# A change to a kernel

A Trainium2 kernel in raw Bass. Each change is traced through the code before it is run; then its result is given, and at the end why.

## The inputs

From the reference program:

~~~python
D_MODEL = 1024
BATCH = 1
SEQ = 256
DEPTH = 2
N_MIXERS = 2
N_A_LAYERS = (DEPTH + 1) // 2
N_B_LAYERS = DEPTH // 2
EPS = 1e-6
D_FF = ((8 * D_MODEL // 3 + 127) // 128) * 128
A_DK = 128
A_DV = 128
A_HEADS = D_MODEL // A_DK
A_CONV = 4
A_CHUNK = 64
B_HD = 64
B_HEADS = D_MODEL // B_HD
B_KV_HEADS = 4
B_WINDOW = 128
B_BLOCK = 128
DEPTH_2 = 1
HEAD_DIM = 64
ATTN_Q_HEADS = D_MODEL // (2 * HEAD_DIM)
ATTN_KV_HEADS = ATTN_Q_HEADS // 4
ATTN_GROUP = ATTN_Q_HEADS // ATTN_KV_HEADS
ATTN_WIDTH = ATTN_Q_HEADS * HEAD_DIM
KV_WIDTH = ATTN_KV_HEADS * HEAD_DIM
WINDOW = 128
BLOCK = 128
ROPE_THETA = 500000.0
ROT_DIM = HEAD_DIM // 4
RWKV_HEADS = D_MODEL // (2 * HEAD_DIM)
RWKV_WIDTH = RWKV_HEADS * HEAD_DIM
DECAY_RANK = 64
ICLR_RANK = 64
GATE_RANK = 128
N_BRANCH = 2
D_FF_2 = 4 * D_MODEL
PLE_DIM = 256
NORM_EPS = 1e-6
GN_EPS = 64e-5
O_Q = 0
O_K = O_Q + ATTN_WIDTH
O_V = O_K + KV_WIDTH
O_RWKV = O_V + KV_WIDTH
O_GATE = O_RWKV + RWKV_COLS
_drawn_inputs = setup_inputs
def setup_inputs(seed=0):
    out = dict(first_inputs(seed))
    for name, value in second_inputs(seed + 1).items():
        if name != "x":
            out[name + "_2"] = value
    return out
def setup_inputs(seed=0):
    import zlib
    import numpy as np
    out = dict(_drawn_inputs(seed))
    spreads = {}
    factors = {'ffn1_norm': 3.741,
     'ffn2_norm': 4.946,
     'a_out_norm': 4.998,
     'b_sinks': 8.577,
     'q_norm_2': 8.0,
     'k_norm_2': 8.0,
     'sink_2': 8.0,
     'w2_2': 4.435,
     'k_k_2': 4.038,
     'k_a_2': 3.266,
     'lnx_w_2': 3.857,
     'lnx_b_2': 8.0,
     'norm_ple_2': 26.328,
     'b_b_in': 6.519,
     'b_b_out': 6.877}
    for name, (base, spread) in spreads.items():
        noise = np.random.default_rng([zlib.crc32(name.encode()), seed]).standard_normal(out[name].shape)
        drawn = base * np.exp(spread * noise) if base else spread * noise
        out[name] = __import__('jax').numpy.asarray(drawn.astype(out[name].dtype))
    for name, factor in factors.items():
        out[name] = (out[name] * factor).astype(out[name].dtype)
    return out
~~~

## The kernel

This version passes the check below. Parts that the changes do not touch are left out, as marked.

~~~python
import numpy as np
import concourse.bass as bass
from concourse import mybir
F32 = mybir.dt.float32
F32R = mybir.dt.float32r
U32 = mybir.dt.uint32
ALU = mybir.AluOpType
ACT = mybir.ActivationFunctionType
AX = mybir.AxisListType
P = 128
T = 256
NB = T // P
D = 1024
# ... lines 14 to 26 left out
ZT = 14
CONST_PARTS = [
    ("ident", P), ("ones", P), ("ones_head", P), ("upto", P), ("rotate", P), ("swap", P), ("cos", T), ("sin", T),
# ... lines 30 to 40 left out
def constants():
# ... lines 42 to 46 left out
    c["ones_head"] = p // 64 == f // 64
# ... lines 48 to 105 left out
PIECE_OF, FILL_OF, COUNT_OF = {}, {}, {}
_p = _f = 0
for _name, _kind, _n in JOBS:
    PIECE_OF[_name], FILL_OF[_name], COUNT_OF[_name] = _p, _f, _n
# ... lines 110 to 116 left out
    def take(self, name, shape, dt=F32):
        n = 1
        for x in shape[1:]:
            n *= x
        n *= 1 if dt == mybir.dt.uint8 else 4
        t = self.nc.alloc_sbuf_tensor_at(name, list(shape), dt, offset=self.at)
        self.at += -(-n // 32) * 32
        assert self.at <= self.end, (name, self.at, self.end)
        return t
# ... lines 126 to 149 left out
def build(nc, A, out, stop=None):
# ... lines 151 to 200 left out
    ones_head = constant("ones_head")
    eps_col = cst[:, CONST_AT["tiny"][0]:CONST_AT["tiny"][0] + 1]
    one_col = cst[:, CONST_AT["tiny"][0] + 3:CONST_AT["tiny"][0] + 4]
    D_ps = nc.alloc_psum_tensor("dense_ps", [P, 4, 512], F32)
    M_ps = nc.alloc_psum_tensor("mixer_ps", [P, 4, 512], F32)
# ... lines 206 to 215 left out
    piece_used = sem("piece_used")
    half_filled = sem("half_filled")
    dense_drained = sem("dense_drained")
# ... lines 219 to 262 left out
    for j in ("gu0", "gu1", "gu2", "gu3", "ff1"):
        chunk_of[j] = n_chunks
        n_chunks += COUNT_OF[j]
# ... lines 266 to 277 left out
    def fill_before(stage):
        return FILL_OF[BEFORE[stage]] if stage in BEFORE else None
    def h_before(stage):
        return 4 * (NORM[stage] - (NORM[stage] > NORM["hybrid"]))
    def wait_half(eng, job, e):
        if e == 0:
            eng.wait_ge(half_filled, wide_jobs.index(job) + 1)
        else:
            eng.wait_ge(piece_used, PIECE_OF[job] + pieces_of[job])
# ... lines 287 to 334 left out
    a_kk, a_kq, a_att, a_lt, a_init, a_silu = (sem(f"a_{n}") for n in ("kk", "kq", "att", "lt", "init", "silu"))
# ... lines 336 to 352 left out
    def inverse_pe(pe, nt_of, x, xt, y, ready, batch, last, beside=lambda lv: None):
# ... lines 354 to 388 left out
    def inverse_act(act, y, batch, beside=lambda lv: None):
        beside(0)
        for lv in range(1, LEVELS):
            for half in range(2):
                act.wait_ge(y_mm, 14 * batch + 2 * lv + half + 1)
                act.activation(y[:, 4 * half:4 * half + 4, :], banks(half, 1), ACT.Copy).then_inc(y_kept, 1)
            beside(lv)
    def inverse_dve(dve, nt_of, x, xt, batch, last, beside=lambda lv: None):
# ... lines 397 to 425 left out
    def mixer_a_pe(pe, run_narrow, wide):
# ... lines 427 to 509 left out
        def beside_input(c, kt):
            if (c, kt) == (2, 7):
                gate_logits()
            if (c, kt) == (3, 7):
                gate_turned()
            if (c, kt) == (5, 7):
# ... lines 516 to 520 left out
            if (c, kt) == (7, 3):
                gate_sums()
                gate_rows(0)
            if (c, kt) == (7, 7):
# ... lines 525 to 528 left out
        pe.wait_ge(dense_drained, 2 + FILL_OF["a_in"] + COUNT_OF["a_in"])
# ... lines 530 to 589 left out
    def mixer_a_act(act, link, narrow, splits):
        f0 = FILL_OF["a_in"]
# ... lines 592 to 598 left out
        def conv(c):
            for i in range(4):
                ps = D_ps[:, 2 * ((f0 + c) % 2) + i // 2, T * (i % 2):T * (i % 2) + T]
                w = cols[:, P + ROWS_B["a_w_conv"][0] + 72 + i + 4 * c:P + ROWS_B["a_w_conv"][0] + 73 + i + 4 * c]
                last = act.activation(qkv[:, 4 * c + i, :], ps, ACT.Copy, scale=w)
# ... lines 604 to 606 left out
            if c == 2:
                act.wait_ge(ba_done, 1)
                act.activation(ba_fm[:, :], M_ps[0:16, 0, 0:T], ACT.Copy).then_inc(ba_kept, 1)
# ... lines 610 to 620 left out
        def roots(g, which):
            act.wait_ge(a_ln, 2 * g + which + 1)
            act.activation(squares_at(g, which), squares_at(g, which), ACT.Exp,
                           scale=-0.5).then_inc(a_rs, 1)
        def decays(g):
            act.wait_ge(a_dsub, g + 1)
            act.activation(dec_t[:, :, :], dec_t[:, :, :], ACT.Exp).then_inc(a_dexp, 1)
        def row_decays(g):
# ... lines 629 to 631 left out
            act.activation(e_row[:, :, :], banks(2, 2).rearrange("p (h b) i -> p b h i", b=2)[:, 1],
                           ACT.Exp).then_inc(a_erow, 1)
        def z(c):
            act.activation(z_gate[:, 4 * c:4 * c + 4, :], D_ps[:, 2 * ((f0 + c) % 2):2 * ((f0 + c) % 2) + 2, :]
                           .rearrange("p a (k t) -> p (a k) t", t=T), ACT.Copy).then_inc(dense_drained, 1)
            if c == 0:
# ... lines 638 to 641 left out
                act.activation(gates[:, G_CUM, :], M_ps[:, 0, 0:16], ACT.Copy)
                act.activation(gates[:, NEG_EG, :], M_ps[:, 0, 0:16], ACT.Exp).then_inc(a_gate[4], 1)
                roots(0, 1)
        def state_kept(g):
            act.wait_ge(a_s, g + 1)
            act.activation(state[:, :, :], banks((3, 1)[g], 1), ACT.Copy).then_inc(a_state, 1)
# ... lines 648 to 652 left out
        def output_root(g):
# ... lines 654 to 657 left out
            act.activation(r2, M_ps[:, (2, 0)[g]:(4, 2)[g], :].rearrange("p a t -> p (a t)"), ACT.Ln, bias=eps_col,
                           scale=1.0 / P).then_inc(a_oln, 1)
            act.wait_ge(a_oln, g + 1)
            act.activation(r2, r2, ACT.Exp, scale=-0.5).then_inc(a_ors, 1)
        act.preload_act_table(ACT.Silu)
# ... lines 663 to 667 left out
        act.activation(gates[:, E_ABS, :], gates[:, X_ABS, :], ACT.Exp, scale=-1.0)
        act.activation(gates[:, E_B, :], gates[:, E_B, :], ACT.Exp, scale=-1.0)
        link(act.activation(small[:, 0:8], bcast[:, 0:8], ACT.Exp))
# ... lines 671 to 673 left out
        act.activation(gates[:, K_DECAY, :], gates[:, K_DECAY, :], ACT.Exp).then_inc(a_gate[6], 1)
# ... lines 675 to 677 left out
        def beside_first(lv):
            if lv == 0:
                act.wait_ge(piece_used, PIECE_OF["a_in"] + 2 * COUNT_OF["a_in"])
# ... lines 681 to 704 left out
        act.preload_act_table(ACT.Silu)
        act.wait_ge(dense_drained, 2 + f0 + COUNT_OF["a_in"])
# ... lines 707 to 713 left out
    def mixer_a_pool(pool):
# ... lines 715 to 717 left out
        pool.wait_ge(piece_used, PIECE_OF["a_out"])
        pool.tensor_copy(SET_A[1]["inv"][:, :, :], over_mid(ident, 8))
        pool.tensor_copy(SET_A[1]["inv_t"][:, :, :], over_mid(ident, 8)).then_inc(a_init, 1)
    def mixer_a_dve(dve, link, narrow, splits, split_act):
        f0 = FILL_OF["a_in"]
# ... lines 723 to 843 left out
        def beside_first(lv):
# ... lines 845 to 855 left out
            if lv == 6:
                query_norm(1)
                dve.wait_ge(piece_used, PIECE_OF["a_out"])
# ... lines 859 to 924 left out
    def att_masks_kept(act, masks):
        act.activation(masks["ident"][:, :], ident, ACT.Copy)
        for i, name in enumerate(masks["names"]):
            last = act.activation(masks["band"][:, i, :], constant(name), ACT.Copy)
        last.then_inc(att_mask, 1)
    def att_act_steps(act, groups, small_, buf, base, places):
        score_at, turn_at, _ = places
        def weights(n):
            act.wait_ge(att_max, base + n + 1)
            nk = groups[n]["keys"]
            for t in range(4):
                act.activation(buf["score"][:, n % 2, t, 0:nk],
                               score_at(n)[:, t // 2, T * (t % 2):T * (t % 2) + nk], ACT.Exp,
                               bias=small_[:, n, 1, t:t + 1], scale=0.125, accum_out=small_[:, n, 3, t:t + 1])
            act.activation(small_[:, n, 2, :], small_[:, n, 2, :], ACT.Exp).then_inc(att_exp, 1)
        def turned_kept(n):
            act.wait_ge(att_turned, base + n + 1)
            keep = slice(0, groups[n]["keys"] // P)
            act.activation(buf["p_t"][:, n % 2, :, keep, :],
                           turn_at(n).rearrange("p b (t k q) -> p (b t) k q", t=2, k=NB)[:, :, keep, :],
                           ACT.Copy).then_inc(att_ptkept, 1)
# ... lines 946 to 998 left out
    def mixer_b_pe(pe, run_narrow, wide):
# ... lines 1000 to 1011 left out
        def beside_input(c, kt):
            if (c, kt) == (1, 2):
                pe.wait_ge(b_qkv, 1)
                keys_turned(0)
            if (c, kt) == (1, 3):
# ... lines 1017 to 1019 left out
            if (c, kt) == (1, 6):
                scores(1)
                turned_(0)
            if (c, kt) == (2, 0):
                values(0)
            if (c, kt) == (2, 2):
# ... lines 1026 to 1028 left out
            if (c, kt) == (2, 3):
                values(1)
                keys_turned(1)
            if (c, kt) == (2, 4):
# ... lines 1033 to 1035 left out
            if (c, kt) == (2, 6):
# ... lines 1037 to 1053 left out
    def mixer_b_act(act, link, narrow, splits):
# ... lines 1055 to 1066 left out
        act.wait_ge(dense_drained, 2 + FILL_OF["b_in"] + 3)
# ... lines 1068 to 1078 left out
    def mixer_b_dve(dve, link, narrow, splits, split_act, before_norm, by_rms):
        f0, p0 = FILL_OF["b_in"], PIECE_OF["b_in"]
        top, shares, kept = att_dve_steps(dve, link, groups_b, small_b, buf_b, ao_hi_b, ao_lo_b, split_act, 0, places_c())
        def drained(c):
            dve.wait_ge(piece_used, p0 + 2 * c + 2)
            ps = D_ps[:, 2 * ((f0 + c) % 2):2 * ((f0 + c) % 2) + 2, :].rearrange("p a (k t) -> p (a k) t", t=T)
            dve.tensor_tensor(qkv_b[:, 4 * c:4 * c + 4, :], ps, by_rms(4), ALU.mult).then_inc(dense_drained, 1)
# ... lines 1086 to 1094 left out
        drained(0)
# ... lines 1096 to 1101 left out
        drained(1)
# ... lines 1103 to 1113 left out
        drained(2)
# ... lines 1115 to 1125 left out
        f0 = FILL_OF["b_out"]
# ... lines 1127 to 1139 left out
    zs = m.take("zs", [P, ZT, T])
    gg = m.take("gg", [P, 4, T])
# ... lines 1142 to 1150 left out
    small_r = m.take("small_r", [P, 64])
# ... lines 1152 to 1156 left out
    g2w = m.take("g2w", [P, 4 * P])
# ... lines 1158 to 1170 left out
    w_sys = m.take("w_sys", [P, 4, P])
    u_tok = m.take("u_tok", [P, 2, 2, P])
    s_bd = m.take("s_bd", [P, 2, P])
    bn1 = m.take("bn1", [P, T])
    m = Map(nc, h_at, arena)
    gram = m.take("gram", [P, 8, 4 * P])
    m = Map(nc, base + 2 * PIECE * 4, raw_at)
    assert PIECE_OF["up_attn"] % SLOTS == 0
    x_raw = m.take("x_raw", [P, 8, P])
    xt_raw = m.take("xt_raw", [P, 8, P])
    ar_raw = m.take("ar_raw", [P, 2, NB, 2, P])
    m = Map(nc, raw_at + 2 * PIECE * 4, raw_at + 4 * PIECE * 4)
    gram_raw = m.take("gram_raw", [P, 8, 4 * P])
    GRAM, X_R, XT_R, AR = (gram_raw, gram), (x_raw, x_r), (xt_raw, xt_r), (ar_raw, ar)
    m = Map(nc, scratch_at, h_at)
    pq = m.take("pq", [P, 2, 2, T])
    e3 = m.take("e3", [P, 2, 3, T])
    kk = m.take("kk", [P, T])
    kk_rs = m.take("kk_rs", [P, T])
    kd1 = m.take("kd1", [P, 2, T])
    bn0 = m.take("bn0", [P, T])
    bn = (bn0, bn1)
    def y_n(i):
        return l_dec[:, 0, i, :]
    def y_c(i):
        return l_dec[:, 1, i, :]
    def y_sq(i):
        return a_lr[:, 0, i, :]
    def bonus(i):
        return a_lr[:, 1, i, :]
    sq_w = gts[:, 0:8, :]
    rs_x, eps_x, mean_w = full3[:, 0, 0, :], full3[:, 0, 1, :], full3[:, 1, 0, :]
    m = Map(nc, arena + 16 * T * 4, end)
    merged = m.take("merged", [P, KD, T])
    branch = m.take("branch", [P, KD, T])
    mg_hi = m.take("mg_hi", [P, KD, T], F32R)
    mg_lo = m.take("mg_lo", [P, KD, T], F32R)
# ... lines 1208 to 1221 left out
    DECAY_RATE = float(np.exp(-0.5))
# ... lines 1223 to 1225 left out
    c_sum, c_shift, c_rank, c_lora, c_lsig, c_g = (sem(f"c_{n}") for n in (
        "sum", "shift", "rank", "lora", "lsig", "g"))
    r_free, r_dec, r_init = sem("r_free"), sem("r_dec"), sem("r_init")
    r_sqk, r_ssk, r_ssm, r_rk, r_kd, r_pq, r_ex, r_ops = (sem(f"r_{n}") for n in (
# ... lines 1230 to 1240 left out
    def z_row(k, i):
        return zs[:, 4 * k + i, :]
    def load_lora(act):
        act.wait_ge(dense_drained, 2 + FILL_OF["in2"])
        act.dma_start(lora[0:64, :, :], A["w2_2"][0].rearrange("d r c -> r d c")).then_inc(lora_loaded, 16)
        act.dma_start(lora[64:128, :, :], A["a2_2"][0].rearrange("d r c -> r d c")).then_inc(lora_loaded, 16)
        act.dma_start(g2w[:, :], A["g2_2"][0]).then_inc(lora_loaded, 16)
    def hybrid_pe(pe, run_narrow, wide):
        f0 = FILL_OF["in2"]
# ... lines 1250 to 1257 left out
        def rates(part, d, to):
            p_ = slice(64 * part, 64 * part + 64)
            for i in range(4):
                last = pe.matmul(to[:, i // 2, T * (i % 2):T * (i % 2) + T], lora[p_, d, P * i:P * i + P],
                                 zs[p_, 12, :], start=True, stop=True)
            last.then_inc(c_lora, 1)
# ... lines 1264 to 1270 left out
        def beside_input(c, kt):
            n = c - 4
            if (c, kt) == (1, 3):
                norms()
            if (c, kt) == (2, 6):
                pe.wait_ge(c_sq, 1)
                five(ones_head, sq).then_inc(c_ss, 1)
            if (c, kt) == (3, 5):
# ... lines 1279 to 1281 left out
                    last = pe.transpose(M_ps[:, 3, P * b:P * b + P], v_c[:, 0, P * b:P * b + P], ident)
                last.then_inc(c_vturn, 1)
            if n == 0 and kt == 1:
                pe.wait_ge(c_qkv, 1)
                pe.matmul(M_ps[:, 3, T:2 * T], constant("swap"), qk[:, 4, :], start=True, stop=True).then_inc(c_vturn, 1)
            if 1 <= n <= 4 and kt == (1 if n == 1 else 0):
                values(n - 1)
            if 0 <= n < 4 and kt == (1 if n else 3):
                if n == 0:
                    pe.wait_ge(c_qkv, 2)
                    pe.wait_ge(att_mask, masks_c["at"])
                scores(n)
            if 0 <= n < 4 and kt == (6 if n else 7):
# ... lines 1295 to 1325 stand in the diff
            pe.wait_ge(r_ops, i + 1)
            if n == 0:
                if i:
                    pe.wait_ge(r_bv, i)
                if i >= 2:
                    pe.wait_ge(r_rv, i - 1)
            elif n == 1:
                pe.wait_ge(r_ssm, i + 1)
                if i:
                    pe.wait_ge(r_bktok, i)
            else:
                pe.wait_ge(r_g, 4 * i + n - 1)
            o_ = quarter_banks(n)
# ... lines 1339 to 1354 left out
        def turned(i):
            pe.wait_ge(r_g, 4 * i + 4)
            for b in range(NB):
                last = pe.transpose(D_ps[:, 2, P * b:P * b + P], zs[:, 8 + i, P * b:P * b + P], ident)
# ... lines 1359 to 1363 left out
        def bonus_sum(i):
            if i:
                pe.wait_ge(r_yc, i)
            for d in range(2):
                last = pe.matmul(M_ps[:, 2, 0:T], ones_head, bn[d][:, :], start=d == 0, stop=d == 1)
            last.then_inc(r_bonus, 1)
        def mean(i):
# ... lines 1371 to 1373 left out
            pe.matmul(M_ps[:, 2, 0:T], ones_head, y_n(i), start=True, stop=True).then_inc(r_mu, 1)
        def variance(i):
# ... lines 1376 to 1378 left out
            pe.matmul(M_ps[:, 3, 0:T], ones_head, y_sq(i), start=True, stop=True).then_inc(r_var, 1)
        def inverse(i):
            def beside(lv):
# ... lines 1382 to 1385 left out
                if lv == 2:
                    if i + 1 < RT:
                        key_square(i + 1)
# ... lines 1389 to 1397 left out
        def apply(i):
# ... lines 1399 to 1442 left out
            for b in range(NB):
                for d in range(2):
                    for h in range(2):
                        p_ = slice(64 * h, 64 * h + 64)
                        pe.matmul(D_ps[p_, 1, P * b:P * b + P], v_tok_r[:, b, p_],
                                  gram_[:, 4 * h + 2 * d + b, 3 * P:4 * P], start=False, stop=False)
            solve(1)
            for b, d in ((0, 0), (1, 1), (0, 1), (1, 0)):
                if (b, d) == (0, 1):
                    pe.wait_ge(r_uk, 2 * i + 2)
                for h in range(2):
                    p_ = slice(64 * h, 64 * h + 64)
                    last = pe.matmul(D_ps[p_, 1, P * b:P * b + P], u_tok[:, 0 if b == d else 1, d, p_],
# ... lines 1456 to 1467 stand in the diff
        mean(RT - 1)
        wide("up_attn", ao_hi_c, ao_lo_c, None, lambda k: variance(RT - 1) if k == 0 else None)
        wide("up_rwkv", rw_hi, rw_lo, (r_split, lambda r: r + 1))
        wide("out2", mg_hi, mg_lo, (m_ready, lambda r: r + 1))
    def hybrid_pool(pool):
        pool.wait_ge(dense_drained, 2 + FILL_OF["in2"])
        pool.memset(zp[:, :, 0:1], 0.0)
        pool.memset(zp[:, :, T + 1:T + 2], 0.0).then_inc(c_edge, 1)
        pool.wait_ge(c_edge, 1)
        for c, (a, b) in enumerate(Z_ROWS):
            pool.wait_ge(dense_drained, 2 + FILL_OF["in2"] + 2 + c)
            pool.tensor_tensor(zs[:, a:b, :], zp[:, a:b, 0:T], zp[:, a:b, 2:T + 2], ALU.add).then_inc(c_sum, 1)
        pool.wait_ge(piece_used, PIECE_OF["in2"] + 2 * COUNT_OF["in2"])
# ... lines 1481 to 1484 left out
        pool.wait_ge(r_free, 1)
        pool.tensor_copy(x_r[:, :, :], over_mid(ident, 8))
        pool.tensor_copy(xt_r[:, :, :], over_mid(ident, 8)).then_inc(r_init, 1)
    def hybrid_act(act, link, narrow, splits):
        load_lora(act)
        f0, p0 = FILL_OF["in2"], PIECE_OF["in2"]
        weights, turned_kept = att_act_steps(act, groups_c, small_c, buf_c, len(groups_b), places_c())
        def rows_scaled(part):
            a, b = Z_ROWS[part]
            act.wait_ge(c_sum, part + 1)
            if part == 0:
                act.wait_ge(c_mu, 1)
            for i in range(a, b):
                last = act.activation(zp[:, i, 1:T + 1], zp[:, i, 1:T + 1], ACT.Copy, scale=small[:, 32 + i:33 + i])
            last.then_inc(c_scaled, 1)
        def rates(order, which, d, tensor, bank):
            act.wait_ge(c_lora, order)
            for i in range(4):
                last = act.activation((l_dec, a_lr)[which][:, d, i, :],
                                      tensor[:, bank + i // 2, T * (i % 2):T * (i % 2) + T], ACT.Sigmoid,
                                      bias=column(("w0_2", "a0_2")[which], 4 * d + i))
            last.then_inc(c_lsig, 1)
# ... lines 1507 to 1513 stand in the diff
        act.wait_ge(norm_mixed, 1)
        link(act.activation(rstd[:, :], mean_w[:, :], ACT.Ln))
        act.activation(rstd[:, :], rstd[:, :], ACT.Exp, scale=-0.5).then_inc(rstd_ready, 1)
        att_masks_kept(act, masks_c)
        splits(1)
        splits(2)
        act.wait_ge(dense_drained, 2 + f0 + 2)
        act.activation(sq[:, 0:5, :], qk[:, 0:5, :], ACT.Square).then_inc(c_sq, 1)
        splits(1)
        act.wait_ge(c_ss, 1)
        for i, (a, b) in enumerate([(0, 2), (2, 4), (4, 5)]):
            last = act.activation(sq[:, a:b, :].rearrange("p k t -> p (k t)"), M_ps[:, i, 0:T * (b - a)], ACT.Ln,
                                  bias=eps_col, scale=1.0 / 64)
        link(last)
        act.activation(sq[:, 0:5, :], sq[:, 0:5, :], ACT.Exp, scale=-0.5).then_inc(c_rs, 1)
# ... lines 1529 to 1531 left out
        for n in range(4):
            splits(1)
            weights(n)
            splits(1)
            if n == 3:
                act.preload_act_table(ACT.Sigmoid)
                act.wait_ge(c_shift, 1)
                act.activation(zs[0:64, 12, :], zs[0:64, 12, :], ACT.Tanh)
                act.activation(zs[:, 13, :], zs[:, 13, :], ACT.Sigmoid).then_inc(c_rank, 1)
            turned_kept(n)
            if n < 2:
                rows_scaled(2 + n)
            if n == 3:
                gates_(0)
# ... lines 1546 to 1564 stand in the diff
        def key_square(i):
            if i:
                act.wait_ge(r_ops, i)
            act.activation(kk_rs[:, :], z_row(1, i), ACT.Square, scale=of_tile("k_k_2", i)).then_inc(r_sqk, 1)
            act.activation(kd1[:, :, :], a_lr[:, :, i, :], ACT.Identity, scale=of_tile("k_a_2", i),
                           bias=small_r[:, 40 + i:41 + i]).then_inc(r_kd, 1)
        def key_root(i):
            act.wait_ge(r_ssm, i + 1)
            link(act.activation(kk_rs[:, :], kk_rs[:, :], ACT.Ln, scale=2.0 ** 24))
            act.activation(kk_rs[:, :], kk_rs[:, :], ACT.Exp, scale=-0.5,
                           bias=cst[:, CONST_AT["tiny"][0] + 2:CONST_AT["tiny"][0] + 3]).then_inc(r_rk, 1)
        def decays(i, d):
            sign = 1.0 - 2.0 * d
            act.wait_ge(r_pq, i + 1)
            act.activation(e3[:, d, 0:2, :], pq[:, d, :, :], ACT.Exp, scale=-DECAY_RATE * sign)
            last = act.activation(e3[:, d, 2, :], pq[:, d, 0, :], ACT.Exp, scale=DECAY_RATE * sign)
            if d:
                last.then_inc(r_ex, 1)
        def turned(i):
            act.wait_ge(r_vturn, i + 1)
            act.activation(v_tok_r[:, :, :], D_ps[:, 2, 0:T].rearrange("p (b i) -> p b i", i=P),
                           ACT.Copy).then_inc(r_vtok, 1)
            act.wait_ge(r_bkt, i + 1)
            act.activation(bk_tok[:, :, :, :], D_ps[:, 3, :].rearrange("p (d x i) -> p d x i", d=2, x=2),
                           ACT.Copy).then_inc(r_bktok, 1)
# ... lines 1590 to 1592 left out
        def y_root(i):
            act.wait_ge(r_var, i + 1)
            link(act.activation(y_sq(i), M_ps[:, 3, 0:T], ACT.Ln, scale=1.0 / 64,
                                bias=cst[:, CONST_AT["tiny"][0] + 1:CONST_AT["tiny"][0] + 2]))
            act.activation(y_sq(i), y_sq(i), ACT.Exp, scale=-0.5).then_inc(r_rv, 1)
        def inverse(i):
            more = i + 1 < RT
            def beside(lv):
                if lv == 0:
                    turned(i)
                    if more:
                        key_square(i + 1)
                if lv == 1 and more and i:
                    act.wait_ge(r_y, i)
                    act.activation(X_R[(i + 1) % 2][:, :, :], over_mid(ident, 8), ACT.Copy)
# ... lines 1608 to 1610 left out
                    if more:
                        decays(i + 1, 0)
                if lv == 3 and more:
                    decays(i + 1, 1)
                    key_root(i + 1)
                if lv == 4 and i:
                    y_root(i - 1)
            inverse_act(act, ly_r, GROUPS_A + i, beside)
        def apply(i):
            for phase in range(2):
                act.wait_ge(r_w, 2 * i + phase + 1)
                act.activation(w_sys[:, :, :], banks(0, 1), ACT.Copy).then_inc(r_wk, 1)
            if i and i + 1 < RT:
# ... lines 1624 to 1640 stand in the diff
        def keep(c, q):
            ps = D_ps[:, 2 * ((f0 + q) % 2):2 * ((f0 + q) % 2) + 2, :].rearrange("p a (k t) -> p (a k) t", t=T)
            if c == 0:
                dve.tensor_tensor(qk[:, 0:4, :], ps, by_rms(4), ALU.mult).then_inc(dense_drained, 1)
            elif c == 1:
                dve.tensor_tensor(qk[:, 4, :], ps[:, 0, :], rstd[:, :], ALU.mult)
                dve.tensor_tensor(v_c[:, 0, :], ps[:, 1, :], rstd[:, :], ALU.mult)
                dve.tensor_tensor(zp[:, 0:2, 1:T + 1], ps[:, 2:4, :], by_rms(2), ALU.mult).then_inc(dense_drained, 1)
            else:
                dve.tensor_tensor(zp[:, 4 * c - 6:4 * c - 2, 1:T + 1], ps, by_rms(4),
                                  ALU.mult).then_inc(dense_drained, 1)
        p0 = PIECE_OF["in2"]
        top, shares, kept = att_dve_steps(dve, link, groups_c, small_c, buf_c, ao_hi_c, ao_lo_c, split_act,
                                          len(groups_b), places_c())
        def drained(c):
            dve.wait_ge(piece_used, p0 + 2 * c + 2)
            if c < 5:
                keep(c, c)
                return
            ps = D_ps[:, 2 * ((f0 + c) % 2):2 * ((f0 + c) % 2) + 2, :].rearrange("p a (k t) -> p (a k) t", t=T)
            dve.tensor_tensor(gts[:, 4 * c - 20:4 * c - 16, :], ps, by_rms(4), ALU.mult).then_inc(dense_drained, 1)
        def shifted(part):
            a, b = Z_ROWS[part]
            dve.wait_ge(c_scaled, part + 1)
            for i in range(a, b):
                last = dve.scalar_tensor_tensor(out=zs[:, i, :], in0=zs[:, i, :], scalar=small[:, 16 + i:17 + i],
# ... lines 1667 to 1678 left out
        drained(0)
        splits(1)
        splits(1)
        drained(1)
# ... lines 1683 to 1692 left out
        drained(2)
# ... lines 1694 to 1703 left out
        dve.tensor_copy(qk[:, 5, :], M_ps[:, 3, T:2 * T]).then_inc(c_qkv, 1)
        for n in range(4):
            splits(1)
            if n:
                kept(n - 1)
            drained(3 + n)
            top(n)
            shares(n)
            splits(1)
            if n == 0:
                shifted(0)
            if n < 3:
                shifted(n + 1)
# ... lines 1717 to 1723 stand in the diff
        link(dve.tensor_scalar(small_r[:, 16:32], small_r[:, 0:16], -0.5, None, ALU.mult))
        both = small_r[:, 16:32].rearrange("p (c b) -> p c b", b=2)
        dve.tensor_tensor(small_r[:, 32:40], both[:, :, 0], both[:, :, 1], ALU.add)
        k_a = ROWS_A["k_a_2"][0]
        dve.tensor_scalar(small_r[:, 40:44], cols[:, k_a:k_a + 4], -1.0, 1.0, ALU.mult, ALU.add).then_inc(r_free, 1)
        def of_tile(name, i):
            at_ = (ROWS_A[name][0] if name in ROWS_A else P + ROWS_B[name][0]) + i
            return cols[:, at_:at_ + 1]
        def by_chunk(ap):
            return ap.rearrange("p (b t) -> p b t", t=P)
        def by_dir(ap):
            return over_mid(ap, 2).rearrange("p d (b t) -> p d b t", t=P)
        def e_of(j):
            return e3[:, :, j, :].rearrange("p d (b t) -> p d b t", t=P)
        def scans(i):
            if i:
                dve.wait_ge(r_ex, i)
            for d in range(2):
                for b in range(NB):
                    at_ = 16 + 2 * (4 * d + i) + b
                    last = dve.tensor_tensor_scan(pq[:, d, d, P * b:P * b + P], ones, l_dec[:, d, i, P * b:P * b + P],
                                                  small_r[:, at_:at_ + 1], ALU.mult, ALU.add)
            link(last)
        def less(i):
            for d in range(2):
                last = dve.tensor_tensor(pq[:, d, 1 - d, :], pq[:, d, d, :], l_dec[:, d, i, :], ALU.subtract)
# ... lines 1750 to 1756 stand in the diff
                dve.wait_ge(r_bkt, i)
            link(dve.tensor_tensor(bk[:, :, 1, :, :], kd1[:, :, :].rearrange("p d (b t) -> p d b t", t=P),
                                   by_dir(z_row(1, i)), ALU.mult))
        def key_bonus(i, d):
            if i:
                dve.wait_ge(r_bonus, i)
            dve.scalar_tensor_tensor(out=by_chunk(bn[d][:, :]), in0=bk[:, d, 1, :, :], scalar=of_tile("r_k_2", 4 * d + i),
                                     in1=by_chunk(z_row(0, i)), op0=ALU.mult, op1=ALU.mult)
        def receptance(i):
            dve.wait_ge(r_ex, i + 1)
            if i >= 2:
                dve.wait_ge(r_y, i - 1)
            dve.tensor_tensor(AR[i % 2][:, :, :, 1, :], by_dir(z_row(0, i)), e_of(0), ALU.mult)
        def key_unit(i):
            dve.wait_ge(r_rk, i + 1)
            link(dve.scalar_tensor_tensor(out=kk[:, :], in0=z_row(1, i), scalar=of_tile("k_k_2", i), in1=kk_rs[:, :],
                                          op0=ALU.mult, op1=ALU.mult))
        def key_rate(i):
            link(dve.tensor_tensor(bk[:, :, 0, :, :], by_dir(kk[:, :]),
                                   a_lr[:, :, i, :].rearrange("p d (b t) -> p d b t", t=P), ALU.mult))
        def key_in(i):
            dve.scalar_tensor_tensor(out=AR[i % 2][:, :, :, 0, :], in0=by_dir(kk[:, :]), scalar=-1.0, in1=e_of(1),
                                     op0=ALU.mult, op1=ALU.mult)
        def key_out(i):
            for x in range(2):
                last = dve.tensor_tensor(bk[:, :, x, :, :], bk[:, :, x, :, :], e_of(2), ALU.mult)
            last.then_inc(r_ops, 1)
        def masked(i, n):
            dve.wait_ge(r_grm, 4 * i + n + 1)
            if i >= 2:
                dve.wait_ge(r_y, i - 1)
# ... lines 1788 to 1798 left out
        def finished(i):
# ... lines 1800 to 1804 left out
            dve.tensor_tensor(z_row(0, i), y_n(i), gg[:, i, :], ALU.mult).then_inc(r_fin, 1)
# ... lines 1806 to 1842 left out
        def apply(i):
# ... lines 1844 to 1849 left out
            if more:
                masked(i + 1, 1)
            dve.wait_ge(r_s, i + 1)
            for d in range(2):
                last = dve.scalar_tensor_tensor(out=s_bd[:, d, :], in0=D_ps[:, 0, P * d:P * d + P],
                                                scalar=small_r[:, 32 + 4 * d + i:33 + 4 * d + i], in1=ones_head,
                                                op0=ALU.mult, op1=ALU.mult)
            last.then_inc(r_sk, 1)
            if more:
                masked(i + 1, 2)
            solved(i, 1)
            if more:
                masked(i + 1, 3)
# ... lines 1863 to 1874 stand in the diff
        key_in(0)
        key_out(0)
        dve.wait_ge(c_edge, 2)
        for n in range(4):
            masked(0, n)
        dve.wait_ge(r_dec, 1)
        for i in range(RT):
            inverse(i)
            apply(i)
        centre(RT - 1)
        finished(RT - 1)
        dve.wait_ge(r_fin, RT)
        def product_of(job, e):
            acc = M_ps if job == "up_rwkv" else D_ps
            pair = 2 * ((FILL_OF[job] + e) % 2)
            return acc[:, pair:pair + 2, :].rearrange("p a (k t) -> p (a k) t", t=T)
        split_act(zs[:, 0:2, :], rw_hi[:, 0:2, :], rw_lo[:, 0:2, :]).then_inc(r_split, 1)
        split_act(zs[:, 2:4, :], rw_hi[:, 2:4, :], rw_lo[:, 2:4, :]).then_inc(r_split, 1)
        splits(1)
        dve.wait_ge(r_split, 2)
        for e in range(2):
            wait_half(dve, "up_attn", e)
            k4 = slice(4 * e, 4 * e + 4)
            dve.tensor_tensor(merged[:, k4, :], product_of("up_attn", e), gts[:, k4, :], ALU.mult).then_inc(dense_drained, 1)
        splits(2)
# ... lines 1900 to 1905 stand in the diff
                                        gts[:, 8 + k:10 + k, :], ALU.mult)
                if k % 4:
                    ins.then_inc(dense_drained, 1)
                    dve.wait_ge(dense_drained, 2 + FILL_OF["up_rwkv"] + e + 1)
                else:
                    link(ins)
                link(dve.tensor_tensor(merged[:, k2, :], merged[:, k2, :], branch[:, k2, :], ALU.add))
                split_act(merged[:, k2, :], mg_hi[:, k2, :], mg_lo[:, k2, :]).then_inc(m_ready, 1)
            if e == 0:
                splits(1)
        splits(3)
    def ple_act(act, link, splits):
        splits(5)
        f0 = FILL_OF["ple_gate"]
        for e in range(2):
            wait_half(act, "ple_gate", e)
            ps = D_ps[:, 2 * ((f0 + e) % 2):2 * ((f0 + e) % 2) + 2, :].rearrange("p a (k t) -> p (a k) t", t=T)
            act.activation(ple_gate[:, 4 * e:4 * e + 4, :], ps, ACT.Sigmoid).then_inc(p_gate, 1)
    def ple_dve(dve, link, splits, norm):
        f0 = FILL_OF["ple"]
# ... lines 1926 to 1938 left out
    with nc.Block() as block:
        @block.sync
        def _(sp):
            def load_piece(p, src0, src1, turn=0, src2=None):
                slot = p % SLOTS
                if p >= SLOTS:
                    sp.wait_ge(piece_used, p - SLOTS + 1 + SLOTS * turn)
# ... lines 1946 to 1960 left out
            def load_gated(job):
                name, layer = gated[job]
                w = A[name][layer].rearrange("(k p) (s n) -> p k s n", p=P, s=2)
                p0 = PIECE_OF[job]
                def chunk(c, j, turn):
                    for r in range(2):
                        cols_ = w[:, 4 * r:4 * r + 4, :, bass.ds(c * 2 * P, 2 * P)]
                        load_piece(p0 + 2 * j + r, cols_[:, :, 0, :], cols_[:, :, 1, :], turn)
                first = 1 if p0 == 0 else 0
# ... lines 1970 to 1975 left out
                n = COUNT_OF[job]
# ... lines 1977 to 1983 left out
            def load_narrow(job):
                w = A[others[job]][0].rearrange("(k p) n -> p k n", p=P)
                p0, n = PIECE_OF[job], COUNT_OF[job]
                def chunk(c, j, turn):
                    for r in range(2):
                        if job == "b_in" and c < 2:
                            q_, k_, v_ = (w[:, 4 * r:4 * r + 4, at_:at_ + n_] for at_, n_ in (
                                (2 * P * c, 2 * P), (1024 + P * c, P), (1280 + P * c, P)))
                            load_piece(p0 + 2 * j + r, q_, k_, turn, v_)
# ... lines 1993 to 1995 left out
                        load_piece(p0 + 2 * j + r, cols_[:, 0:2, :], cols_[:, 2:4, :], turn)
# ... lines 1997 to 2002 left out
            def load_wide(job):
                name, layer = downs.get(job) or (others[job], 0)
                w = A[name][layer].rearrange("(k p) n -> k p n", p=P)
                p0, n = PIECE_OF[job], COUNT_OF[job]
                def turn(t):
                    for r in range(4):
# ... lines 2009 to 2011 left out
                        load_piece(p0 + r, w[bass.ds(k, 1)].rearrange("a p n -> (a p) n"),
                                   w[bass.ds(k + 1, 1)].rearrange("a p n -> (a p) n"), t)
                repeat(sp, n // 4, turn)
                for r in range(n // 4 * 4, n):
                    load_piece(p0 + r, w[2 * r], w[2 * r + 1])
# ... lines 2017 to 2064 left out
        def _(pe):
# ... lines 2066 to 2069 left out
            def narrow(job):
                p0, f0 = PIECE_OF[job], FILL_OF[job]
                h0 = h_before(stage_of[job])
                def chunk(j, turn, first=False, beside=lambda c, r: None):
                    pair = (f0 + j) % 2
                    pe.wait_ge(dense_drained, f0 + j + 1 + 2 * turn)
                    for r in range(2):
                        p = p0 + 2 * j + r
                        pe.wait_ge(lo_ready, p + 1 + 4 * turn)
                        for k in range(4):
                            kt = 4 * r + k
                            if first and kt % 2 == 0:
                                pe.wait_ge(h_ready, h0 + kt // 2 + 1)
                            for nt in range(4):
# ... lines 2084 to 2086 left out
                                last = three(o, part(w_hi), part(w_lo), h_hi[:, kt, :], h_lo[:, kt, :],
                                             start=kt == 0 and nt % 2 == 0, stop=kt == KD - 1 and nt % 2 == 1)
                            if k < 3:
                                beside(j, kt)
                        last.then_inc(piece_used, 1)
# ... lines 2092 to 2095 left out
            def run_narrow(job, beside=None, after_two=lambda: None):
                n = COUNT_OF[job]
# ... lines 2098 to 2112 left out
            def wide(job, mh, ml, ready=None, beside=lambda k: None, midway=lambda: None, halves=False,
                     quarter=lambda at_: None):
                p0, f0, n = PIECE_OF[job], FILL_OF[job], COUNT_OF[job]
# ... lines 2116 to 2118 left out
                for r in range(n):
                    p = p0 + r
# ... lines 2121 to 2129 left out
                    for at_, (k, nt) in enumerate(order):
                        kt = 2 * r + k
# ... lines 2132 to 2136 left out
                        last = three(o, w_hi[:, p % SLOTS, w0:w0 + P], w_lo[:, p % SLOTS, w0:w0 + P],
                                     mh[:, kt, :], ml[:, kt, :],
                                     start=kt == 0 and nt % 2 == 0, stop=kt == 2 * n - 1 and nt % 2 == 1)
# ... lines 2140 to 2147 left out
                    last.then_inc(piece_used, 1)
# ... lines 2149 to 2232 left out
        def _(act):
            link = Chain(act, sem("act_chain"))
            ahead = [0]
            def split_hi(turn=0, q=0):
# ... lines 2237 to 2241 left out
                act.activation(w_hi[:, p % SLOTS, :], raw[:, p % SLOTS, :], ACT.Copy).then_inc(hi_ready, 1)
            def splits(n):
                n = min(n, n_pieces - ahead[0])
                def turn(t):
                    for q in range(4):
                        split_hi(t, q)
                repeat(act, n // 4, turn)
                ahead[0] += n // 4 * 4
                for _ in range(n % 4):
                    split_hi()
                    ahead[0] += 1
            def narrow(job, body, links=0, first=0, n=None, close=True):
                n, p0 = n or COUNT_OF[job], PIECE_OF[job] + 2 * first
                if stage_of[job] in SPLIT_AHEAD:
                    lead = int(stage_of[job] in LATE_SCALE and first == 0)
                    if lead:
                        act.wait_ge(piece_used, p0 + 2)
# ... lines 2259 to 2261 left out
                    def turn(t):
                        for i in range(2):
                            c = lead + i
                            split_hi(t, 2 * i)
                            act.wait_ge(piece_used, p0 + 2 * c + 2 + 4 * t)
# ... lines 2267 to 2271 left out
                    for c in range(lead + 2 * turns, n):
# ... lines 2273 to 2276 left out
                        act.wait_ge(piece_used, p0 + 2 * c + 2)
# ... lines 2278 to 2281 left out
                def turn(t):
                    for q in range(2):
                        split_hi(t, 2 * q)
                        split_hi(t, 2 * q + 1)
                        act.wait_ge(piece_used, p0 + 2 * q + 2 + 4 * t)
# ... lines 2287 to 2289 left out
                if n % 2:
                    split_hi(0, 0)
                    act.wait_ge(piece_used, p0 + 2 * n)
# ... lines 2293 to 2295 left out
            def norm(stage):
# ... lines 2297 to 2304 left out
                for half in range(2):
# ... lines 2306 to 2311 left out
                    if late:
# ... lines 2313 to 2315 left out
                        for k in range(4 * half, 4 * half + 4):
                            ins = act.activation(h_hi[:, k, :], xT[:, k, :], ACT.Copy, scale=column(name, c0 + k))
# ... lines 2318 to 2327 left out
                if stage == "hybrid":
                    for k in range(KD):
                        ins = act.activation(sq_w[:, k, :], xT[:, k, :], ACT.Square, scale=column("final_norm", k))
# ... lines 2331 to 2338 left out
                link(act.activation(rstd[:, :], (D_ps if stage == "ple" else M_ps)[:, 0, 0:T], ACT.Ln, bias=eps_col,
                                    scale=1.0 / D))
                act.activation(rstd[:, :], rstd[:, :], ACT.Exp,
                               scale=-1.0 if stage == "ffn4" else -0.5).then_inc(rstd_ready, 1)
# ... lines 2343 to 2347 left out
            act.activation(xT[:, 4:8, :], D_ps[:, :, 0:T], ACT.Copy).then_inc(dense_drained, 2)
            for s in STAGES[1:-1]:
                norm(s)
                if s in ("ffn0", "ffn1", "ffn2", "ffn3", "ffn4"):
                    up, down = jobs_of[s]
                    f0 = FILL_OF[up]
# ... lines 2354 to 2367 left out
                    act.preload_act_table(ACT.Silu)
# ... lines 2369 to 2382 left out
            for e in range(2):
                act.wait_ge(out_turned, e + 1)
                act.activation(y_tok[:, :, 512 * e:512 * e + 512], M_ps[:, 2 * e:2 * e + 2, :],
                               ACT.Copy).then_inc(out_kept, 1)
        @block.vector
        def _(dve):
# ... lines 2389 to 2397 left out
            def splits(n):
                n = min(n, n_pieces - ahead[0])
                def turn(t):
                    for q in range(4):
                        split_lo(t, q)
                repeat(dve, n // 4, turn)
                ahead[0] += n // 4 * 4
                for _ in range(n % 4):
                    split_lo()
                    ahead[0] += 1
            def narrow(job, body, links=0, first=0, n=None, close=True):
                n, p0 = n or COUNT_OF[job], PIECE_OF[job] + 2 * first
                if stage_of[job] in SPLIT_AHEAD:
                    lead = int(stage_of[job] in LATE_SCALE and first == 0)
                    if lead:
                        dve.wait_ge(piece_used, p0 + 2)
# ... lines 2414 to 2416 left out
                    def turn(t):
                        for i in range(2):
                            c = lead + i
                            split_lo(t, 2 * i)
                            dve.wait_ge(piece_used, p0 + 2 * c + 2 + 4 * t)
# ... lines 2422 to 2426 left out
                    for c in range(lead + 2 * turns, n):
# ... lines 2428 to 2431 left out
                        dve.wait_ge(piece_used, p0 + 2 * c + 2)
# ... lines 2433 to 2436 left out
                def turn(t):
                    for q in range(2):
                        split_lo(t, 2 * q)
                        split_lo(t, 2 * q + 1)
                        dve.wait_ge(piece_used, p0 + 2 * q + 2 + 4 * t)
# ... lines 2442 to 2444 left out
                if n % 2:
                    split_lo(0, 0)
                    dve.wait_ge(piece_used, p0 + 2 * n)
# ... lines 2448 to 2487 left out
            def residual(job, scale):
                f0 = FILL_OF[job]
                for e in range(2):
# ... lines 2491 to 2493 left out
                    dve.scalar_tensor_tensor(out=x2, in0=D_ps[:, pair:pair + 2, :].rearrange("p a n -> p (a n)"),
                                             scalar=scale, in1=x2, op0=ALU.mult, op1=ALU.add).then_inc(dense_drained, 1)
# ... lines 2496 to 2525 left out
            for s in STAGES[1:-1]:
# ... lines 2527 to 2530 left out
                if s in ("ffn0", "ffn1", "ffn2", "ffn3", "ffn4"):
                    up, down = jobs_of[s]
                    f0, c0 = FILL_OF[up], chunk_of[up]
# ... lines 2534 to 2571 left out
            if STAGES[-2] != "ple":
                dve.wait_ge(dense_drained, 2 + FILL_OF[jobs[-1]] + 2)
# ... lines 2574 to 2593 left out
~~~

## The check

Each version is built for the chip and then run in the instruction-level simulator with its race detector on. The run must end, and the outputs must be finite and agree with the reference within bounds. A version can fail by a data race, a semaphore race, a deadlock, NaN or inf, wrong values, a read of memory that it has not written, or a refusal by the build. The simulator fills memory that was never written with NaN and refuses most reads of bytes that still belong to an earlier tile.

## Change 1, to the kernel above

~~~diff
--- before.py
+++ after.py
@@ -1295,31 +1295,27 @@
                 if n:
                     pe.wait_ge(att_out, base_ + n)
                 turned_(n)
-            if (c, kt) == (8, 2):
+            if (c, kt) == (8, 1):
                 pe.wait_ge(lora_loaded, 48)
                 pe.wait_ge(c_rank, 1)
                 rates(0, 0, M_ps[:, 0:2, :])
-            if (c, kt) == (8, 4):
+            if (c, kt) == (8, 3):
                 pe.wait_ge(att_out, base_ + 4)
                 rates(0, 1, M_ps[:, 2:4, :])
-            if (c, kt) == (8, 6):
+            if (c, kt) == (8, 4):
                 pe.wait_ge(dense_drained, 2 + f0 + 8)
                 other = 2 * ((f0 + 7) % 2)
                 rates(1, 0, D_ps[:, other:other + 2, :])
+            if (c, kt) == (8, 6):
+                pe.wait_ge(c_lsig, 1)
+                rates(1, 1, M_ps[:, 0:2, :])
         run_narrow("in2", beside_input)
-        pe.wait_ge(dense_drained, 2 + f0 + COUNT_OF["in2"])
-        own = 2 * ((f0 + 8) % 2)
-        rates(1, 1, D_ps[:, own:own + 2, :])
-        pe.wait_ge(c_lsig, 1)
-        for i in range(4):
-            last = pe.matmul(M_ps[:, i // 2, T * (i % 2):T * (i % 2) + T], g2w[:, P * i:P * i + P], zs[:, 13, :],
-                             start=True, stop=True)
-        last.then_inc(c_lora, 1)
         def key_square(i):
             pe.wait_ge(r_sqk, i + 1)
             if i:
                 pe.wait_ge(r_vtok, i)
-            pe.matmul(D_ps[:, 2, 0:T], ones_head, kk_rs[:, :], start=True, stop=True).then_inc(r_ssk, 1)
+            pe.matmul((D_ps if i else M_ps)[:, 2, 0:T], ones_head, kk_rs[:, :], start=True,
+                      stop=True).then_inc(r_ssk, 1)
         def gram_quarter(i, n):
             d, b = divmod(n, 2)
             ar_ = AR[i % 2]
@@ -1456,12 +1452,15 @@
                                      gram_[:, 4 * h + 2 * d + b, P:2 * P], start=False,
                                      stop=(b, d) == (1, 0))
             last.then_inc(r_y, 1)
-        pe.wait_ge(r_free, 1)
+        key_square(0)
         pe.wait_ge(c_lsig, 4)
-        key_square(0)
-        pe.wait_ge(c_g, 1)
+        for i in range(4):
+            last = pe.matmul(M_ps[:, i // 2, T * (i % 2):T * (i % 2) + T], g2w[:, P * i:P * i + P], zs[:, 13, :],
+                             start=True, stop=True)
+        last.then_inc(c_lora, 1)
         for n in range(4):
             gram_quarter(0, n)
+        pe.wait_ge(c_g, 1)
         for i in range(RT):
             inverse(i)
             apply(i)
@@ -1507,7 +1506,7 @@
         def gates_(c):
             act.wait_ge(dense_drained, 2 + f0 + 5 + c + 1)
             g4 = gts[:, 4 * c:4 * c + 4, :]
-            act.activation(g4, g4, ACT.Sigmoid)
+            return act.activation(g4, g4, ACT.Sigmoid)
         act.wait_ge(ss_ready, NORM["hybrid"] + 1)
         link(act.activation(rs_x[:, :], M_ps[:, 0, 0:T], ACT.Ln, bias=eps_col, scale=1.0 / D))
         act.activation(rs_x[:, :], rs_x[:, :], ACT.Exp, scale=-0.5).then_inc(rstd_ready, 1)
@@ -1546,19 +1545,12 @@
                 gates_(1)
         splits(1)
         rates(1, 0, 0, M_ps, 0)
-        splits(1)
+        splits(2)
         rates(2, 0, 1, M_ps, 2)
-        gates_(2)
         rates(3, 1, 0, D_ps, 2 * ((f0 + 7) % 2))
-        act.wait_ge(piece_used, p0 + 18)
-        splits(1)
-        rates(4, 1, 1, D_ps, 2 * ((f0 + 8) % 2))
-        gates_(3)
+        rates(4, 1, 1, M_ps, 0)
         act.preload_act_table_set(LN_EXP)
-        act.wait_ge(c_lora, 5)
-        act.activation(gg[:, :, :], M_ps[:, 0:2, :].rearrange("p b (k t) -> p (b k) t", t=T), ACT.Copy).then_inc(c_g, 1)
         act.wait_ge(r_free, 1)
-        act.activation(small_r[:, 32:40], small_r[:, 32:40], ACT.Exp, scale=DECAY_RATE).then_inc(r_dec, 1)
         def of_tile(name, i):
             at_ = (ROWS_A[name][0] if name in ROWS_A else P + ROWS_B[name][0]) + i
             return cols[:, at_:at_ + 1]
@@ -1624,17 +1616,21 @@
                 act.activation(XT_R[(i + 1) % 2][:, :, :], over_mid(ident, 8), ACT.Copy).then_inc(r_init, 1)
             act.wait_ge(r_y, i + 1)
             act.activation(y_n(i), D_ps[:, 1, 0:T], ACT.Copy).then_inc(r_yk, 1)
-        act.wait_ge(c_lsig, 4)
         key_square(0)
-        act.wait_ge(dense_drained, 2 + FILL_OF["in2"] + COUNT_OF["in2"])
         decays(0, 0)
         decays(0, 1)
         key_root(0)
+        act.wait_ge(c_lora, 5)
+        act.activation(gg[:, :, :], M_ps[:, 0:2, :].rearrange("p b (k t) -> p (b k) t", t=T), ACT.Copy).then_inc(c_g, 1)
+        act.activation(small_r[:, 32:40], small_r[:, 32:40], ACT.Exp, scale=DECAY_RATE).then_inc(r_dec, 1)
         for i in range(RT):
             inverse(i)
             apply(i)
         y_square(RT - 1)
         y_root(RT - 1)
+        act.preload_act_table(ACT.Sigmoid)
+        gates_(2)
+        gates_(3).then_inc(c_lsig, 1)
         splits(7)
     def hybrid_dve(dve, link, narrow, splits, split_act, by_rms):
         f0 = FILL_OF["in2"]
@@ -1717,7 +1713,7 @@
         splits(1)
         kept(3)
         drained(7)
-        splits(1)
+        splits(2)
         dve.wait_ge(c_lsig, 2)
         link(dve.tensor_reduce(small_r[:, 0:16], l_dec[:, :, :, :].rearrange("p d i (b t) -> p (d i b) t", t=P),
                                AX.X, ALU.add))
@@ -1750,7 +1746,7 @@
             last.then_inc(r_pq, 1)
         def key_max(i):
             dve.wait_ge(r_ssk, i + 1)
-            dve.tensor_scalar(kk_rs[:, :], D_ps[:, 2, 0:T], 1e-24, None, ALU.max).then_inc(r_ssm, 1)
+            dve.tensor_scalar(kk_rs[:, :], (D_ps if i else M_ps)[:, 2, 0:T], 1e-24, None, ALU.max).then_inc(r_ssm, 1)
         def key_now(i):
             dve.wait_ge(r_kd, i + 1)
             if i:
@@ -1863,12 +1859,11 @@
         dve.wait_ge(r_free, 1)
         scans(0)
         less(0)
-        drained(8)
-        splits(1)
         key_max(0)
         key_now(0)
         key_bonus(0, 0)
         key_bonus(0, 1)
+        drained(8)
         key_unit(0)
         key_rate(0)
         receptance(0)
@@ -1900,6 +1895,7 @@
         dve.wait_ge(dense_drained, 2 + FILL_OF["up_attn"] + 2)
         for e in range(2):
             wait_half(dve, "up_rwkv", e)
+            dve.wait_ge(c_lsig, 5)
             for k in (4 * e, 4 * e + 2):
                 k2 = slice(k, k + 2)
                 ins = dve.tensor_tensor(branch[:, k2, :], product_of("up_rwkv", e)[:, k % 4:k % 4 + 2, :],
~~~

### Trace

**1. Hunks in order.**
- PE `beside_input`: the rates move to (8,1), (8,3), (8,4), and `rates(1, 1)` moves to (8,6) into `M_ps` banks 0-1 behind `c_lsig` 1. The waits on `dense_drained` and the gg matmuls leave this place.
- PE `key_square`: for i = 0 the output moves from `D_ps` bank 2 to `M_ps` bank 2.
- PE tail: `r_free` wait removed; `key_square(0)` precedes `c_lsig` 4; gg matmuls follow; `c_g` is waited after the gram quarters.
- ACT `gates_` returns its instruction.
- ACT: `splits(1)` becomes `splits(2)`; the wait `piece_used, p0 + 18` and its split go; `rates(4, ...)` reads `M_ps` 0; gates 2 and 3 and the gg and `small_r` activations move later.
- ACT: `act.wait_ge(c_lsig, 4)` and the `dense_drained` wait around `key_square(0)` are removed; `gates_(3)` now increments `c_lsig`.
- DVE: `splits(2)` after `drained(7)`; `key_max` reads `M_ps` for i = 0; `drained(8)` follows `key_bonus`; a wait for `c_lsig` 5 is added.

**2. Do the earlier slots get called and stay free of a cycle?** (8,3) has k = 3, outside the printed `if k < 3`; the call at such a kt is left out, but (1,3), where `norms()` sits, uses the same path. At (8,4), `dense_drained` 2+f0+8 comes from `drained(7)`, which waits `piece_used` p0+16, already reached. At (8,6), `c_lsig` 1 comes from ACT `rates(1, 0, 0, M_ps, 0)`, which needs only `c_lora` 1 from (8,1) and the preceding split. No cycle in these.

**3. Split counts.** ACT had 1+1+1 and then 7; it now has 1+2 and then 7. DVE had 1 after `drained(7)` and 1 after `drained(8)`; it now has 2 after `drained(7)`. Totals match. `raw_at + 4 * PIECE * 4` as the end of the upper raw half suggests four slots; the second new split is that of p0+19. Its slot was last used by p0+15, so it needs `piece_used` p0+16, which chunk 7 supplies. The split's own waits are left out, but the count asks nothing of chunk 8.

**4. PSUM banks of the rates.** `M_ps` 0-1 hold `c_lora` 1, then `c_lora` 4. PE waits `c_lsig` 1 before the second write, and that increment sits on the last of the four ACT reads. The gg matmuls use the same banks after `c_lsig` 4, which follows the ACT reads of `c_lora` 4. `M_ps` bank 2 held `rates(0, 1)`; `key_square(0)` waits `r_sqk` 1, issued by ACT after `rates(2, 0, 1, M_ps, 2)`. The PSUM page calls the ScalarE queue strict FIFO, so that read came before.

**5. Do gram quarters before `c_g` overwrite gg?** `quarter_banks` is left out. Its waits point elsewhere: n = 0 waits `r_bv` and `r_rv`, the readers of `M_ps` 2 and 3; n = 1 waits `r_ssm` and `r_bktok`, the readers of `D_ps` 2 and 3; n = 2 and 3 wait for earlier `r_g` values. Banks 0-1 of `M_ps` are not indicated, and `inverse` still comes behind `c_g`. For i = 0, bank 2 is read by `key_max(0)` before `key_out(0)` raises `r_ops`. This suspicion does not hold on the printed lines.

**6. Raw-slot scratch.** `AR[0]` is `ar_raw`, laid over slot memory. `receptance(0)` still follows `drained(8)`, which waits `piece_used` p0+18, so PE has finished chunk 8. `kk_rs`, `kd1` and `e3` are now written before `drained(8)`; what else lies between `scratch_at` and `h_at` is left out, so whether `rstd` shares it cannot be told.

**7. Gates.** `gates_(2)` and `gates_(3)` wait `dense_drained` up to 2+f0+9. `up_attn` uses `gts[:, 0:8]` only. `up_rwkv` reads `gts[:, 8 + k...]` after `c_lsig` 5. ACT reaches the gates after `y_root(RT - 1)`, whose `r_var` comes inside `up_attn`; the first of the two pieces of `up_attn` is split by then, and `variance(RT - 1)` runs beside that piece (`k == 0`). No deadlock.

**8. What did the removed `act.wait_ge(c_lsig, 4)` protect?** ACT waited for its own increments. Writers: `rates(3, 1, 0, ...)` and `rates(4, 1, 1, M_ps, 0)` write `(l_dec, a_lr)[which][:, d, i, :]`, so `a_lr[:, 0, 0:4]` and `a_lr[:, 1, 0:4]`, with `c_lsig` 3 and 4 on each i = 3. Reader: `key_square(0)` runs `act.activation(kd1[:, :, :], a_lr[:, :, i, :], ACT.Identity, ...)` at i = 0, reading `a_lr[:, 0, 0]` and `a_lr[:, 1, 0]`.

Is there another semaphore path from the write to that read? The new ACT order is `rates(3)`, `rates(4)`, table preload, `act.wait_ge(r_free, 1)`, Square into `kk_rs`, Identity into `kd1`. `r_free` is raised by DVE after `dve.wait_ge(c_lsig, 2)`, `tensor_reduce` and `small_r` arithmetic, all printed. It proves only the two `l_dec` rates; it can reach 1 while rates 3 and 4 are still running. PE's new `c_lsig` 4 wait stands after its `key_square(0)` and feeds nothing ACT waits on before the Identity.

**9. Is FIFO issue enough on ScalarE?** The Trainium skill's VectorE page reports a same-engine read-after-write without a semaphore reading stale data, including a ScalarE accumulator output used by the next op, and says AWS's compiler treats such an edge as needing a semaphore. That page also records that one intervening DVE op removes the staleness; here several ACT instructions intervene, so stale values are unlikely, but nothing orders the pair by semaphore.

The kernel keeps the discipline everywhere printed: `link(...)` between Ln and Exp, `act.wait_ge(a_oln, g + 1)` on ACT's own increment, `dve.wait_ge(r_free, 1)` and `dve.wait_ge(r_fin, RT)` on DVE's own. For later i the `a_lr` data is covered by intervening cross-engine waits such as `r_ops`; only the i = 0 read is exposed.

**10. Remaining reads.** DVE `key_rate(0)` reads `a_lr` after `r_kd` and `r_rk`, both later than the rates on ACT's FIFO. `decays(0, d)` wait `r_pq`, and `key_root(0)` waits `r_ssm`. The gg copy waits `c_lora` 5. These are ordered.

**11. Weighing.** PSUM reuse, split counts, gates and wait cycles close on printed lines, with `quarter_banks` and the scratch map unseen. The standing fault is the ACT write of `a_lr` by rates 3 and 4 against the ACT read in `key_square(0)`, no longer ordered by any semaphore. It is present on every schedule. A race report there is the forecast; correct values without a report remain possible if the detector accepts ScalarE queue order.

Verdict before the run: it fails with a data race (chance of passing: 30 in 100).

### Result

The version failed with a data race.

~~~text
RaceCondition: Single-core race (core 0)
READ(a_lr_120) without proper synchronization with prior op WRITE(a_lr_120) which is Activation instruction #517, but this READ is only synchronized with Activation instructions through #516.
Prior Instruction I-13730 : ACT Activation wait:S[c_lora]>=3 out=[dt.float32@a_lr_120_set:[[2048, 128], [1, 256]]] in=[dt.float32@dense_ps_set:[[2048, 128], [1, 256]], dt.float32@cols_55_set+232:[[256, 128], [1, 1]], 1, 0] func=ActivationFunctionType.Sigmoid 
Current Instruction I-13742 : ACT Activation out=[dt.float32@kd1_153_set:[[512, 128], [1, 512]]] in=[dt.float32@a_lr_120_set:[[2048, 128], [1024, 2], [1, 256]], dt.float32@small_r_123_set+40:[[64, 128], [1, 1]], dt.float32@cols_55_set+114:[[256, 128], [1, 1]], 0] func=ActivationFunctionType.Identity  update:S[r_kd]++1
~~~

## Trying a fix

Step 8 found it: #517 (I-13730, `c_lora` 3) is the first Sigmoid of `rates(3, 1, 0, ...)`, and I-13742 is the `kd1` Identity. Order through #516 excludes both `a_lr` rates. ACT must again wait for `c_lsig` 4 before `key_square(0)`.

~~~diff
--- before.py
+++ after.py
@@ -1617,4 +1617,5 @@
             act.wait_ge(r_y, i + 1)
             act.activation(y_n(i), D_ps[:, 1, 0:T], ACT.Copy).then_inc(r_yk, 1)
+        act.wait_ge(c_lsig, 4)
         key_square(0)
         decays(0, 0)
~~~

The fourth increment follows both `a_lr` rates, so the Identity becomes ordered behind every Sigmoid it reads. All four increments come earlier on ACT, and the fifth comes after this wait, so neither deadlock nor a semaphore race should arise. The remaining risk is `e3`, which `decays(0, 0)` may now write before `drained(8)`, on a scratch map left out; that is likely harmless. Chance of passing: 85 in 100.

The patched version failed with a data race.

~~~text
RaceCondition: Single-core race (core 0)
READ(rstd_62) without proper synchronization with prior op WRITE(e3_150) which is Activation instruction #529, but this READ is only synchronized with Activation instructions through #526.
Prior Instruction I-13748 : ACT Activation wait:S[r_pq]>=1 out=[dt.float32@e3_150_set+768:[[1536, 128], [1, 512]]] in=[dt.float32@pq_149_set+512:[[1024, 128], [1, 512]], 0, 0.6065306597126334, 0] func=ActivationFunctionType.Exp 
Current Instruction I-15708 : DVE TensorTensor wait:S[piece_used]>=180 out=[dt.float32@gts_114_set+3072:[[4096, 128], [1, 1024]]] in=[dt.float32@dense_ps_set+1024:[[2048, 128], [1, 1024]], dt.float32@rstd_62_set:[[256, 128], [0, 4], [1, 256]]] op=AluOpType.mult  update:S[dense_drained]++1
~~~

### A second try, on top of the first

The first fault is gone; another that it hid now shows. Prior ACT #529 (I-13748) is the first Exp of `decays(0, 1)`: offset 768 is d = 1 of `e3`. Current DVE I-15708 is `drained(8)`, writing `gts` from `rstd`, whose bytes `e3` shares. DVE is ordered only through #526, by recount the `kd1` Identity behind `r_kd`. Change 1 removed ACT's `dense_drained` wait, while `r_pq` comes from `less(0)`, now ahead of `drained(8)`. The repair tried here holds the `e3` writes until `rstd` has been read. Restoring the wait before `decays(0, 0)` covers both directions of `e3` and keeps the new DVE order; `key_square(0)` needs none, since it ran ahead of that wait before the change too.

~~~diff
--- before.py
+++ after.py
@@ -1619,4 +1619,5 @@
         act.wait_ge(c_lsig, 4)
         key_square(0)
+        act.wait_ge(dense_drained, 2 + FILL_OF["in2"] + COUNT_OF["in2"])
         decays(0, 0)
         decays(0, 1)
~~~

`drained(8)` raises the awaited count after its `rstd` read, so no `e3` write can precede it. It needs chunk 8, `r_ssk` and `r_kd`, all supplied before the restored wait; `r_ex` and `r_rk` are wanted only after `drained(8)`, so no cycle forms. The remaining risk is another scratch overlap, such as `bn0` or `bk` now written before `drained(8)`, or a left-out line of `quarter_banks`. Chance of passing: 84 in 100.

The patched version passed the check.

The run confirms both restored waits as a cure; the first patch's run shows that the first alone is not enough, and neither version was run on a chip. It gives up the early `decays(0, ...)` and `key_root(0)`. Whether the d = 0 half of `e3` needs the wait is untested. "likely harmless" guessed at a left-out map and was false. "now ahead of `drained(8)`" is false: `less(0)` stood ahead before the change too. The reason given for leaving `key_square(0)` without the wait does not hold: it ran ahead of the deleted wait, but behind the wait in `gates_(3)`, which asked for the same count, 2+f0+9. That it needs no such wait rests on the left-out scratch map, and only this run's pass speaks for it.

## Why change 1 failed

The first rule comes from the check: queue order on Activation does not order a read after a write; a wait or an explicit drain must cover the writer. `act.wait_ge(c_lsig, 4)` had protected the read of `a_lr` in the passing kernel.

The second fault has another rule: where two tiles share bytes, the engine that writes the later tile must wait until another engine's last read of the earlier one is done. `r_pq` proves that `pq` is ready and says nothing of the read of `rstd` in `drained(8)`, which DVE issues after `less(0)`. Three waits for the `dense_drained` count that `drained(8)` raises had each protected that read: the deleted one on ACT, PE's deleted one ahead of `rates(1, 1, ...)`, whose `c_lora` 4 ACT waits for, and the one in `gates_(3)`, which change 1 moved behind the `e3` writes. Restoring the deleted one on ACT is enough.

For a chip the first case is unclear. The VectorE page measured stale same-engine reads, a ScalarE accumulator case included, but for consecutive operations; here several activations lie between. The page says that one intervening DVE op removes the staleness.

The trace in hindsight. The forecast of a data race was right, and step 8 decided it. Step 11 names one standing fault, but there were two. Step 10 looks only at reads, so its "These are ordered" does not reach the `e3` writes of `decays(0, d)`. Step 1 is false where "the waits on `dense_drained`" leave PE's `beside_input` and the lines after it: one leaves, and the wait for 2+f0+8 stays, now at (8,4).

The first patch's run answers the question that step 6 left open: `e3` does share bytes with `rstd`. Step 6 passes over `bn0` and `bk`, which DVE now writes before `drained(8)`.

Step 2 is false where `c_lsig` 1 "needs only `c_lora` 1 from (8,1) and the preceding split": `gates_(1)` stands earlier on ACT and waits `dense_drained` 2+f0+7. `drained(6)` supplies that, so no cycle follows.

Step 5 calls the waits of n = 1 "the readers of `D_ps` 2 and 3"; at i = 0 `key_max` reads `M_ps` bank 2, as the step itself then uses.

Step 3 guesses the slot count, and step 5 rests on the unseen `quarter_banks`; the patched version's pass raised no report against either. The first result settles step 11's doubt about the detector: it does not accept ScalarE queue order.

To carry over. When an edit deletes an engine's wait, or moves one later, list that engine's later reads of the data the semaphore counted and its later writes over bytes that another tile may share. Check that the waits that remain before them prove the last writer and the last reader, and not only an earlier group.
